# A change to a kernel

A Trainium2 kernel in raw Bass. Each change is traced through the code before it is run; then its result is given, and at the end why.

## The inputs

From the reference program:

~~~python
D_MODEL = 1024
BATCH = 1
SEQ = 512
DEPTH = 2
CHUNK = 64
N_EVEN = (DEPTH + 1) // 2
N_ODD = DEPTH // 2
LRU_WIDTH = 512
LRU_BLOCKS = 8
LRU_BLOCK = LRU_WIDTH // LRU_BLOCKS
LRU_CONV = 4
LRU_C = 8.0
SB_HEADS = 8
SB_HEAD_DIM = 64
SB_WIDTH = SB_HEADS * SB_HEAD_DIM
SB_QBLOCK = 128
EVEN_IN = 2 * LRU_WIDTH + 3 * SB_WIDTH
EVEN_MIX = LRU_WIDTH + SB_WIDTH
SW_HEADS = 16
SW_KV_HEADS = 4
SW_GROUPS = SW_HEADS // SW_KV_HEADS
SW_HEAD_DIM = 64
SW_WINDOW = 128
SW_WINDOW_CHUNKS = SW_WINDOW // CHUNK
ODD_IN = (SW_HEADS + 2 * SW_KV_HEADS) * SW_HEAD_DIM
ROPE_THETA = 10000.0
D_FF = 2816
FFN_CONV = 3
RMS_EPS = 1e-6
kernel_name = "hybrid_rglru_stickbreak_swa_convffn"
~~~

The reference program's inputs, by name, type and shape:

~~~text
x: float32 [1, 512, 1024]
positions: int32 [1, 512]
even_w_in: float32 [1, 1024, 2560]
even_conv_w: float32 [1, 4, 512]
even_conv_b: float32 [1, 512]
lru_w_a: float32 [1, 8, 64, 64]
lru_b_a: float32 [1, 8, 64]
lru_w_x: float32 [1, 8, 64, 64]
lru_b_x: float32 [1, 8, 64]
lru_lambda: float32 [1, 512]
even_w_out: float32 [1, 1024, 1024]
odd_w_qkv: float32 [1, 1024, 1536]
odd_sinks: float32 [1, 16]
odd_w_o: float32 [1, 1024, 1024]
ffn_w_up: float32 [2, 1024, 5632]
ffn_conv_w: float32 [2, 3, 5632]
ffn_conv_b: float32 [2, 5632]
ffn_w_down: float32 [2, 2816, 1024]
norm_mix_pre: float32 [2, 1024]
norm_mix_post: float32 [2, 1024]
norm_ffn_pre: float32 [2, 1024]
norm_ffn_post: float32 [2, 1024]
~~~

## The kernel

This version passes the check below. Parts that the changes do not touch are left out, as marked.

~~~python
from contextlib import ExitStack
import numpy as np
import concourse.bass as bass
from concourse import mybir
F32 = mybir.dt.float32
F32R = mybir.dt.float32r
BF16 = mybir.dt.bfloat16
I32 = mybir.dt.int32
ALU = mybir.AluOpType
ACT = mybir.ActivationFunctionType
AX = mybir.AxisListType
P = 128
T = 512
D = 1024
DT = D // P
TT = T // P
LRU = 512
LT = LRU // P
HD = 64
SB_HEADS = 8
PAIRS = SB_HEADS // 2
F = 2816
FT = F // P
CHUNK = 64
NCH = T // CHUNK
# ... lines 26 to 32 stand in the diff
WIDE_K = [(0, 4), (4, 8), (8, 12), (12, 16), (16, 20), (20, FT)]
WIDE_TAIL = 4
N_IN, N_OUT, N_UP, N_DOWN, N_QKV = 10, 4, FT, 4 * len(DOWN_K), 6
U_IN = 0
# ... lines 37 to 48 left out
V_CONVB, V_BA, V_BX, V_LAM = V_CONV + 16, V_CONV + 20, V_CONV + 24, V_CONV + 28
# ... lines 50 to 61 left out
U_V = U_QKV + 2
# ... lines 63 to 95 left out
def build(nc, io, out):
    es = ExitStack()
    def sem(name):
        return es.enter_context(nc.semaphore(name))
    base = (nc.sbuf_base + 31) // 32 * 32
    where = [base]
    def at(name, shape, dt, offset):
        return nc.alloc_sbuf_tensor_at(name, shape, dt, offset=offset)
# ... lines 104 to 110 left out
    def place(name, shape, dt):
        t = at(name, shape, dt, where[0])
        where[0] += size(shape, dt)
        return t
    w_raw, w_lo, w_hi = [], [], []
    for s in range(RING):
        w_lo.append(at(f"w_lo{s}", [P, UK, 2, P], F32R, where[0]))
        w_raw.append(place(f"w_raw{s}", [P, UK, 2, P], F32))
        w_hi.append(place(f"w_hi{s}", [P, UK, 2, P], F32R))
        where[0] += SLOT_PAD
    x = place("x", [P, DT, T], F32)
    m_at = where[0]
    m = at("m", [P, DT, T], F32, m_at)
    hx_hi = place("hx_hi", [P, DT, T], F32R)
    hx_lo_f32 = at("hx_lo_f32", [P, DT, T], F32, where[0])
    hx_lo = place("hx_lo", [P, DT, T], F32R)
# ... lines 127 to 134 stand in the diff
    narrow = place("narrow", [P, 10, 8], F32)
    std = place("std", [P, TT], F32)
    rcol = place("rcol", [P, TT], F32)
    sink = place("sink", [P, 8], F32)
    nsink = place("nsink", [P, 8], F32)
    sink_row = place("sink_row", [P, 16], F32)
    rbc = place("rbc", [P, T], F32)
    tables_at = where[0]
    cos_t = place("cos_t", [P, T], F32)
    sin_t = place("sin_t", [P, T], F32)
    sumsq_at = where[0]
# ... lines 146 to 153 stand in the diff
    begin_at(128)
    g0 = where[0]
    big0 = g0 + 320
    g_hi = place("g_hi", [P, FT, T], F32R)
    g_lo = place("g_lo", [P, FT, T], F32R)
    where[0] += big0 - g0
    assert where[0] <= nc.sbuf_usable_end, (where[0], nc.sbuf_usable_end)
    sq = [at(f"sq{b}", [P, T], F32, tmp0 + (0, 2, 3)[b] * T * 4) for b in range(3)]
    diag = at("diag", [P, TT, P], F32, tmp0 + T * 4)
    class big:
        at_ = big0
    def inbig(name, shape, dt):
        t = at(name, shape, dt, big.at_)
        big.at_ += size(shape, dt)
# ... lines 168 to 176 stand in the diff
    q_at = big.at_
# ... lines 178 to 196 stand in the diff
    ya_hi = at("ya_hi", [P, LT, T], F32R, big.at_)
    lru_a = at("lru_a", [P, LT, T], F32, big.at_)
    lru_r = inbig("lru_r", [P, LT, T], F32)
    ya_lo = at("ya_lo", [P, LT, T], F32R, big.at_)
    lru_i = inbig("lru_i", [P, LT, T], F32)
    gr = at("gr", [P, LT, T], F32, big.at_)
    xc_sw = at("xc_sw", [P, LT, T], F32, big.at_)
    lru_th = inbig("lru_th", [P, LT, T], F32)
    pos_i = at("pos_i", [P, T], I32, big.at_)
    assert big.at_ + T * 4 <= nc.sbuf_usable_end
    gate_w = at("gate_w", [P, 2, LT, P], F32, tables_at)
    ang, turns, angc = (at(n, [P, T], F32, big0 + (24 + i) * T * 4) for i, n in enumerate(("ang", "turns", "angc")))
    for layer in range(2):
        x_at = big0 + (1 + layer) * DT * T * 4
        w_lo.append(at(f"w_lo_x{layer}", [P, UK, 2, P], F32R, x_at))
        w_raw.append(at(f"w_raw_x{layer}", [P, UK, 2, P], F32, x_at))
# ... lines 213 to 222 left out
    big.at_ = big0
# ... lines 224 to 226 left out
    big.at_ = mix0
# ... lines 228 to 248 left out
    ps = es.enter_context(nc.psum_tensor("ps", [P, 8 * T], F32))
    def bank(b, n=1):
        return ps[:, T * b:T * (b + n)]
# ... lines 252 to 281 left out
        return n if n < 4 else 6 + n % 2
    def gate_bank(g):
        return bank(g % 3)
    SB_OUT = 3
# ... lines 286 to 293 stand in the diff
    w_loaded = [sem(f"w_loaded{s}") for s in range(RING + len(OWN_SLOT))]
    up_first = sem("up_first")
# ... lines 296 to 302 stand in the diff
        "sq_done", "sum_done", "ms_mm", "std_done", "rcol_done", "diag_done", "bc_mm", "rbc_done"))
    psq_done, psum_done, pms_mm, pstd_done, prcol_done, pdiag_done, pbc_mm = (sem(n) for n in (
        "psq_done", "psum_done", "pms_mm", "pstd_done", "prcol_done", "pdiag_done", "pbc_mm"))
    ahalf_mm, ahalf_evac = sem("ahalf_mm"), sem("ahalf_evac")
    psq_last = sem("psq_last")
    setup_v, setup_a = sem("setup_v"), sem("setup_a")
    xc_swapped = sem("xc_swapped")
    xc_center, xc_tap, gate_mm, gate_act, lru_act, lru_dve = (sem(n) for n in (
# ... lines 311 to 320 stand in the diff
    rope_raw, rope_tables, rope_cos, rope_mul, rope_done, v_shift, v_raw = (sem(n) for n in (
        "rope_raw", "rope_tables", "rope_cos", "rope_mul", "rope_done", "v_shift", "v_raw"))
    k_copied, sinkm_done = sem("k_copied"), sem("sinkm_done")
    s_mm, smax_done, negm_done, p_done, ex_done, sw_step, pn_done, pt_mm, pt_copied, o_mm = (sem(n) for n in (
        "s_mm", "smax_done", "negm_done", "p_done", "ex_done", "sw_step", "pn_done", "pt_mm", "pt_copied", "o_mm"))
    last_gain_in, xtok_mm, xtok_copied, mtok_mm, mtok_sq, mtok_done = (sem(n) for n in (
        "last_gain_in", "xtok_mm", "xtok_copied", "mtok_mm", "mtok_sq", "mtok_done"))
    tok_sum, tok_std, tok_rms, out_done, stored = (sem(n) for n in ("tok_sum", "tok_std", "tok_rms", "out_done", "stored"))
# ... lines 329 to 357 left out
    def piece_wait(engine, n, early, done):
        if n >= LAST_PIECE:
            engine.wait_ge(done, n - LAST_PIECE + 1)
        else:
            engine.wait_ge(early, n + 1)
    def load_piece(engine, n):
        u, ks = first_piece(n)
        engine.dma_start(w_raw[u][:, ks].rearrange("p k b n -> p k (b n)"), io["even_w_in"][4 + 2 * u][:, ks]).then_inc(first_in[n], 16)
    @block.sync
    def _(sp_):
        def slot_free(u, i=None, per=0):
            if i is not None:
                sp_.wait_ge(unit_done, i * per + (u - RING + 1))
            elif slot_before(u) >= 0:
                sp_.wait_ge(unit_done, slot_before(u) + 1)
        def load(u, src, dst=None):
            sp_.dma_start(w_raw[buffer(u)][:] if dst is None else dst, src).then_inc(w_loaded[slot(u)], 16)
# ... lines 375 to 378 left out
        def load_cols(u, w, c0):
            slot_free(u)
            load(u, cols(w, c0), whole(buffer(u)))
        w_in, w_qkv = io["even_w_in"], io["odd_w_qkv"]
        order = [1024, 1536, 2048, 0, 256, 1280, 1792, 2304, 512, 768]
        def load_x(i):
            sp_.dma_start(x[:, i, :], io["x_t"][P * i:P * i + P, :]).then_inc(x_loaded[i], 16)
        load_x(0)
        load_x(1)
        load_piece(sp_, 2)
        load_piece(sp_, 3)
        for q in (2, 4, 6):
            load_x(q)
            load_piece(sp_, 2 + q)
# ... lines 393 to 399 stand in the diff
        sp_.dma_start(sink_row[:], io["odd_sinks"][0:1, :].broadcast_to([P, 16])).then_inc(sink_in, 16)
        for g, name in enumerate(("lru_w_a", "lru_w_x")):
            wv = io[name][0].rearrange("(i a) c d -> a c i d", a=2)
            for a in range(2):
                r = HD * (a if g == 0 else 1 - a)
                sp_.dma_start(gate_w[r:r + HD, g, :, HD * a:HD * a + HD], wv[a]).then_inc(gates_in, 16)
        for u in range(3, N_IN):
            load_cols(u, w_in, order[u])
            if u == 8:
                sp_.wait_ge(xc_tap, 3 * LT)
                for a in range(2):
                    r = HD * (1 - a)
                    sp_.dma_start(xc_sw[r:r + HD], xc[HD * a:HD * a + HD]).then_inc(xc_swapped, 16)
        for layer in range(2):
            if layer == 1:
                def swap_halves(i):
                    for b in range(2):
                        sp_.wait_ge(rope_raw, 2 * i + b + 1)
                        for a in range(4):
                            c = a ^ 1
                            sp_.dma_start(rsw[i % 2][b][32 * a:32 * a + 32, :], rp[i % 2][b][32 * c:32 * c + 32, :]).then_inc(rope_sw[i % 2][b], 16)
# ... lines 421 to 426 left out
                sp_.wait_ge(rope_done, 4)
                for kv in range(KV):
                    a, b = kv % 2, 1 - kv % 2
                    sp_.dma_start(kk[HD * b:HD * b + HD, kv, :], kk[HD * a:HD * a + HD, kv, :]).then_inc(k_copied, 16)
                sp_.wait_ge(v_raw, 4)
                sp_.dma_start(v1s[0:64, 1:TT, :], v1[64:128, 0:TT - 1, :]).then_inc(v_shift, 16)
                sp_.dma_start(v1s[64:128, 1:TT, :], v1[0:64, 1:TT, :]).then_inc(v_shift, 16)
# ... lines 434 to 436 left out
                sp_.wait_ge(unit_done, U_QKV + N_QKV)
                load_cols(U_LAST_OUT, io["odd_w_o"], 768)
                sp_.wait_ge(rope_done, 12)
                sp_.dma_start(last_gain[:], io["norm_ffn_post"][1:2, :].broadcast_to([P, D])).then_inc(last_gain_in, 16)
            if layer == 0:
                for j in range(N_OUT):
                    if U_OUT[0] + j == U_OUT_END:
                        sp_.wait_ge(unit_done, N_IN)
# ... lines 445 to 449 left out
            if layer == 0:
                sp_.wait_ge(av_mm, PAIRS)
            else:
                sp_.wait_ge(o_mm, SW_STEPS)
# ... lines 454 to 477 left out
        for t in range(TT):
            for h in range(2):
                half = slice(h * D // 2, (h + 1) * D // 2)
                sp_.wait_ge(out_done, 2 * t + h + 1)
                sp_.dma_start(out[0, P * t:P * t + P, half], m_tok[:, t, half]).then_inc(stored, 16)
        sp_.wait_ge(stored, 16 * 2 * TT)
    @block.gpsimd
    def _(pool):
        def pre_norm(p):
            for i in range(1, DT):
                pool.wait_ge(sq_done, DT * p + i + 1)
                if i == 1:
                    pool.wait_ge(pms_mm, 2 * p)
                    ins = pool.tensor_tensor(sumsq[:], sq[0][:], sq[1][:], ALU.add)
                else:
                    pool.wait_ge(sum_done, pre_sums(p) + i - 1)
                    ins = pool.tensor_tensor(sumsq[:], sumsq[:], sq[i % 2][:], ALU.add)
                ins.then_inc(sum_done, 1)
        def whole_sums(bi, n):
            for i in range(1, n):
                pool.wait_ge(psq_done, post_squares(bi) + i + 1)
                if i == 1:
                    pool.wait_ge(ms_mm, bi + 1)
                    ins = pool.tensor_tensor(sumsq[:], sq[0][:], sq[1][:], ALU.add)
                else:
                    pool.wait_ge(psum_done, post_sums(bi) + i - 1)
                    ins = pool.tensor_tensor(sumsq[:], sumsq[:], sq[i % 3][:], ALU.add)
# ... lines 505 to 537 left out
    def _(act):
        def split_hi(u, k=UK, i=None, per=RING, cnt=0):
            s = slot(u)
            at_ = loaded_at(u)
            act.wait_ge(w_loaded[s], at_ if i is None else i * cnt + at_)
            act.activation(w_hi[buffer(u)][:, 0:k], w_raw[buffer(u)][:, 0:k], ACT.Copy).then_inc(w_hi_done, 1)
        def square(p, i, src):
# ... lines 545 to 548 left out
            act.activation(sq[i % 2][:], src, ACT.Square).then_inc(sq_done, 1)
        def root(p):
            act.wait_ge(ms_mm, p + 1)
            act.activation(std[:], bank(7)[:, 0:TT], ACT.Sqrt, scale=1.0 / D, bias=eps).then_inc(std_done, 1)
        def post_square(bi, q, src):
# ... lines 554 to 561 left out
            if q in (last_square(bi, 0), last_square(bi, 1)):
                act.activation(sq[q % 3][:, 0:HALF], src[:, 0:HALF], ACT.Square).then_inc(psq_done, 1)
                act.activation(sq[q % 3][:, HALF:T], src[:, HALF:T], ACT.Square).then_inc(psq_last, 1)
                return
            act.activation(sq[q % 3][:], src, ACT.Square).then_inc(psq_done, 1)
        def post_root(bi, h):
            act.wait_ge(pms_mm, 2 * bi + h + 1)
            act.activation(std[:, 2 * h:2 * h + 2], bank(7)[:, 2 * h:2 * h + 2], ACT.Sqrt, scale=1.0 / D, bias=eps).then_inc(pstd_done, 1)
        eps = narrow[:, 9, 0:1]
        def first_split_hi(n):
            u, ks = first_piece(n)
            act.wait_ge(first_in[n], 16)
            act.activation(w_hi[u][:, ks], w_raw[u][:, ks], ACT.Copy).then_inc(piece_signal(n, first_hi, w_hi_done), 1)
        def first_hx_hi(i):
            act.wait_ge(x_loaded[i], 16)
            act.activation(hx_hi[:, i, :], x[:, i, :], ACT.Identity, scale=gain(0, 0, i)).then_inc(hx_hi_done, 1)
        act.dma_start(vec[:, 0:16], io["vectors"][:, 0:16]).then_inc(pregain_in, 16)
# ... lines 579 to 600 left out
        act.activation(narrow[:, 1, 0:LT], narrow[:, 0, 0:LT], ACT.Exp, scale=-1.0).then_inc(setup_a, 1)
        def sines():
            act.wait_ge(setup_v, 3)
            act.activation(sin_t[:], ang[:], ACT.Sin).then_inc(setup_a, 1)
# ... lines 605 to 631 stand in the diff
        def center_tap(t):
            act.wait_ge(half_evac, 6 + t + 1)
            act.activation(xc[:, t, :], (ug, uv)[t % 2][:], ACT.Identity, scale=col(V_CONV + 12 + t),
                           bias=col(V_CONVB + t)).then_inc(xc_center, 1)
        def lru_gates():
            for t in range(LT):
                for b, (dst, bias) in enumerate(((lru_r, V_BA), (lru_i, V_BX))):
                    act.wait_ge(gate_mm, 2 * t + b + 1)
                    act.activation(dst[:, t, :], gate_bank(2 * t + b), ACT.Sigmoid, bias=col(bias + t)).then_inc(gate_act, 1)
            act.wait_ge(setup_v, 2)
# ... lines 642 to 662 stand in the diff
            if p == 2:
                lru_decays()
# ... lines 665 to 671 stand in the diff
                sb_out(0)
                center_tap(3)
            if p == 1:
                split_hi(8)
                sb_out(1)
# ... lines 677 to 685 stand in the diff
        for t in (0, 2):
# ... lines 687 to 693 stand in the diff
        split_hi(U_OUT_END)
        sines()
        def whole_squares(bi, i, u):
# ... lines 697 to 708 left out
        def half_out(bi, h, j, u):
            i = 3 if bi == 1 else 1 + j
            half_square(bi, h, j, u)
            act.activation(m[:, 2 * i:2 * i + 2, tokens_of(h)], halves(out_half_bank(u, h)),
                           ACT.Copy).then_inc(group_evac if h else ahalf_evac, 1)
        def raw(i):
# ... lines 715 to 718 left out
            for b in range(2):
                act.activation(halves(rp[i % 2][b][:]), out_tile(u, group_banks(group_of(u)), b), ACT.Copy,
                               scale=SCALE if i else 1.0).then_inc(rope_raw, 1)
        def boundary(bi, which, layer, last, splits):
            def hi(h, i):
                act.wait_ge(x_new, 2 * DT * bi + DT * h + i + 1)
                act.activation(hx_hi[:, i, tokens_of(h)], x[:, i, tokens_of(h)], ACT.Identity,
                               scale=gain(which, layer, i)).then_inc(hx_hi_done, 1)
# ... lines 727 to 756 left out
        def ffn_up(layer, j, u, i=None):
# ... lines 758 to 762 left out
            act.activation(cg[:], ug[:], ACT.Identity, scale=col(ffn_vec(layer, 2, j)), bias=col(ffn_vec(layer, 3, j))).then_inc(center, 1)
            act.wait_ge(group_evac, evacuated(g) if i is None else i * RING + evacuated(g))
            if i is not None or j or layer:
                act.wait_ge(g_ready, f)
            act.activation(cv[:], uv[:], ACT.Identity, scale=col(ffn_vec(layer, 2, j + FT)), bias=col(ffn_vec(layer, 3, j + FT))).then_inc(center, 1)
# ... lines 768 to 773 left out
            act.activation(tile_(g_hi, j), cv[:], ACT.Copy).then_inc(g_hi_done, 1)
# ... lines 775 to 830 left out
        for t in range(TT):
            c0 = T * group_banks(group_of(U_V)) + 256 * t
# ... lines 833 to 877 left out
    def _(dve):
        def split_lo(u, k=UK, i=None):
            s = buffer(u)
            dve.wait_ge(w_hi_done, u + 1 if i is None else i * RING + (u + 1))
            dve.tensor_tensor(w_lo[s][:, 0:k], w_raw[s][:, 0:k], w_hi[s][:, 0:k], ALU.subtract).then_inc(w_lo_done, 1)
        def split_lo_part(u, k0, k1):
            s = buffer(u)
            dve.wait_ge(w_hi_done, u + 1)
            ins = dve.tensor_tensor(w_lo[s][:, k0:k1], w_raw[s][:, k0:k1], w_hi[s][:, k0:k1], ALU.subtract)
            if k1 == UK:
                ins.then_inc(w_lo_done, 1)
        def split_columns(u):
            s = buffer(u)
            dve.wait_ge(w_hi_done, u + 1)
            for b, done in enumerate((up_first, w_lo_done)):
                dve.tensor_tensor(w_lo[s][:, :, b], w_raw[s][:, :, b], w_hi[s][:, :, b], ALU.subtract).then_inc(done, 1)
        def inverse_rms(p):
# ... lines 895 to 899 left out
            for t in range(TT):
                ins = dve.tensor_scalar(diag[:, t, :], ident, rcol[:, t:t + 1], None, ALU.mult)
            ins.then_inc(diag_done, 1)
        def post_inverse(bi, h):
# ... lines 904 to 906 left out
            for t in (2 * h, 2 * h + 1):
                ins = dve.tensor_scalar(diag[:, t, :], ident, rcol[:, t:t + 1], None, ALU.mult)
            ins.then_inc(pdiag_done, 1)
# ... lines 910 to 914 left out
        def first_split_lo(n):
            u, ks = first_piece(n)
            piece_wait(dve, n, first_hi, w_hi_done)
            dve.tensor_tensor(w_lo[u][:, ks], w_raw[u][:, ks], w_hi[u][:, ks], ALU.subtract).then_inc(piece_signal(n, first_lo, w_lo_done), 1)
        def first_hx_lo(i):
            dve.wait_ge(hx_hi_done, i + 1)
            dve.scalar_tensor_tensor(out=hx_lo[:, i, :], in0=x[:, i, :], scalar=gain(0, 0, i), in1=hx_hi[:, i, :],
                                     op0=ALU.mult, op1=ALU.subtract).then_inc(hx_ready, 1)
        def first_sum(i):
            dve.wait_ge(sq_done, i + 1)
            if i == 1:
                ins = dve.tensor_tensor(sumsq[:], sq[0][:], sq[1][:], ALU.add)
            else:
                dve.wait_ge(sum_done, i - 1)
                ins = dve.tensor_tensor(sumsq[:], sumsq[:], sq[i % 2][:], ALU.add)
            ins.then_inc(sum_done, 1)
# ... lines 931 to 939 left out
        for i in range(2, DT):
# ... lines 941 to 943 left out
            if i % 2 == 0:
                first_split_lo(3 + i)
            if i >= 3:
# ... lines 947 to 957 stand in the diff
        split_lo(2)
        inverse_rms(0)
        spread(0)
        chain = sem("setup_chain")
        made = [0]
        def step(ins):
            made[0] += 1
            ins.then_inc(chain, 1)
            dve.wait_ge(chain, made[0])
        def rotary_angles():
            c1 = 6.28125
            c2 = float(np.float32(np.int64((2 * np.pi - c1) * 2 ** 20) / 2.0 ** 20))
            c3 = float(2 * np.pi - c1 - c2)
            magic = 12582912.0
            pi = float(np.nextafter(np.float32(np.pi), np.float32(0)))
            dve.wait_ge(pos_in, 16)
# ... lines 974 to 983 left out
        def softplus_lambda():
# ... lines 985 to 991 left out
            for k in (15, 13, 11, 9, 7, 5, 3):
                step(dve.scalar_tensor_tensor(out=q, in0=q, scalar=1.0 / k, in1=s2, op0=ALU.add, op1=ALU.mult))
            step(dve.scalar_tensor_tensor(out=q, in0=q, scalar=1.0, in1=s, op0=ALU.add, op1=ALU.mult))
            step(dve.tensor_scalar(s, vec[:, V_LAM:V_LAM + LT], -1.0, 0.0, ALU.mult, ALU.max))
            step(dve.scalar_tensor_tensor(out=q, in0=q, scalar=2.0, in1=s, op0=ALU.mult, op1=ALU.add))
            step(dve.tensor_scalar(plam[:], q, 8.0, None, ALU.mult))
            dve.tensor_scalar(nlam[:], q, -8.0, None, ALU.mult).then_inc(setup_v, 1)
        def rotary_signs():
            dve.wait_ge(setup_a, 3)
            step(dve.tensor_scalar(sin_t[:], sin_t[:], rope_sign, None, ALU.mult))
            dve.wait_ge(sink_in, 16)
            v = sink_row[:].rearrange("p (k g h) -> p g k h", g=2, h=2)
# ... lines 1004 to 1028 stand in the diff
        def half_done(n):
            if n % 2:
                dve.wait_ge(unit_done, n // 2 + 1)
            else:
                dve.wait_ge(half_mm, n // 2 + 1)
        def evac_q(n, t):
            half_done(n)
            dve.tensor_tensor(qT[:, t, :], bank(half_bank(n)), rbc[:], ALU.mult).then_inc(half_evac, 1)
        def evac_k(n, t):
            half_done(n)
            dve.scalar_tensor_tensor(out=kT[t][:], in0=bank(half_bank(n)), scalar=SCALE, in1=rbc[:],
                                     op0=ALU.mult, op1=ALU.mult).then_inc(half_evac, 1)
        def evac_v(n, c0):
            half_done(n)
            for t in (2 * (n % 2), 2 * (n % 2) + 1):
                ins = dve.tensor_scalar(v0[:, t, c0:c0 + 256], bank(half_bank(n))[:, 256 * (t % 2):256 * (t % 2) + 256], rcol[:, t:t + 1], None, ALU.mult)
            ins.then_inc(half_evac, 1)
# ... lines 1046 to 1050 left out
        def taps(t):
            dve.wait_ge(xc_center, t + 1)
            for s in range(1, 4):
                if s > 1:
                    dve.wait_ge(xc_tap, 3 * t + s - 1)
                dve.scalar_tensor_tensor(out=xc[:, t, s:], in0=(ug, uv)[t % 2][:, 0:T - s], scalar=col(V_CONV + 4 * (3 - s) + t),
                                         in1=xc[:, t, s:], op0=ALU.mult, op1=ALU.add).then_inc(xc_tap, 1)
# ... lines 1058 to 1074 left out
            evac(n)
        softplus_lambda()
        split_lo(3)
        evac(4)
# ... lines 1079 to 1093 stand in the diff
                taps(1)
                split_lo(5)
                split_lo(6)
                evac(8)
# ... lines 1098 to 1101 left out
            if p == 1:
                split_lo(7)
                split_lo(8)
                evac(12)
                sb_out(1)
                evac(13)
# ... lines 1108 to 1122 stand in the diff
                evac(17)
                for t in range(LT):
# ... lines 1125 to 1131 stand in the diff
        for t in (0, 2):
            dve.wait_ge(ya_hi_done, t // 2 + 1)
            dve.tensor_tensor(ya_lo[:, t:t + 2], xc[:, t:t + 2], ya_hi[:, t:t + 2], ALU.subtract).then_inc(ya_ready, 1)
        sb_out(3)
# ... lines 1136 to 1142 stand in the diff
            for b in range(2):
                dve.wait_ge(psq_done, post_squares(bi) + 2 * i + b + 1)
                ins = dve.tensor_copy(m[:, 2 * i + b, :], bank(group_banks(group_of(u)) + b))
            ins.then_inc(group_evac, 1)
        def last_half_a_sum(bi):
            q = last_square(bi, 0)
            for b, squared in enumerate((psq_done, psq_last)):
                dve.wait_ge(squared, 2 * bi + 1 if b else post_squares(bi) + q + 1)
                dve.wait_ge(psum_done, post_sums(bi) + 5 + b)
                dve.tensor_tensor(sumsq[:, 0:HALF], sumsq[:, 0:HALF], sq[q % 3][:, tokens_of(b)], ALU.add).then_inc(psum_done, 1)
# ... lines 1153 to 1158 left out
        def boundary(bi, post, pre, last, splits):
# ... lines 1160 to 1170 left out
            def add(h, i):
                dve.wait_ge(post_t, 2 * DT * bi + DT * h + i + 1)
                dve.tensor_tensor(x[:, i, tokens_of(h)], x[:, i, tokens_of(h)], bank(6 + h)[:, HALF:T], ALU.add).then_inc(x_new, 1)
            def lo(h, i):
                dve.wait_ge(hx_hi_done, DT + 2 * DT * bi + DT * h + i + 1)
                dve.scalar_tensor_tensor(out=hx_lo[:, i, tokens_of(h)], in0=x[:, i, tokens_of(h)], scalar=gain(*pre, i),
                                         in1=hx_hi[:, i, tokens_of(h)], op0=ALU.mult, op1=ALU.subtract).then_inc(hx_ready, 1)
# ... lines 1178 to 1202 left out
        def ffn_up(layer, j, u, i=None):
# ... lines 1204 to 1206 left out
            dve.wait_ge(unit_done, u + 1 if i is None else i * RING + (u + 1))
# ... lines 1208 to 1211 left out
            for s in (1, 2):
                for b, (src, dst) in enumerate(((ug, cg), (uv, cv))):
# ... lines 1214 to 1217 left out
                    dve.scalar_tensor_tensor(out=dst[:, s:], in0=src[:, 0:T - s], scalar=col(ffn_vec(layer, 2 - s, j + FT * b)),
                                             in1=dst[:, s:], op0=ALU.mult, op1=ALU.add).then_inc(tapped, 1)
# ... lines 1220 to 1229 left out
        def token_gains(half, t):
# ... lines 1231 to 1244 left out
            for h in range(2):
                part = slice(h * D // 2, (h + 1) * D // 2)
# ... lines 1247 to 1282 left out
        def rope_finish(i):
            u = ROPE_UNITS[i]
            r, sw = rp[i % 2], rsw[i % 2]
            for b in range(2):
                src = out_tile(u, group_banks(group_of(u)), b)
                dve.wait_ge(rope_sw[i % 2][b], 64 * (i // 2 + 1))
                if i == 0:
                    ins = dve.tensor_tensor(halves(r[b][:]), src, halves(cos_t[:]), ALU.mult)
                else:
                    ins = dve.scalar_tensor_tensor(out=halves(r[b][:]), in0=src, scalar=SCALE, in1=halves(cos_t[:]),
# ... lines 1293 to 1368 left out
    def _(pe):
# ... lines 1370 to 1443 left out
        def spread(n):
            pe.wait_ge(diag_done, n + 1)
            pe.matmul(bank(6 if n else 4), ones, diag[:].rearrange("p t c -> p (t c)"), start=True, stop=True).then_inc(bc_mm, 1)
# ... lines 1447 to 1469 left out
        def unit(u, src, i=None, hooks=None):
# ... lines 1471 to 1473 left out
            columns(u, range(UK), src, group_banks(g), signal_first=src is y, hooks=hooks).then_inc(unit_done, 1)
# ... lines 1475 to 1486 left out
        def half(n, between=None):
            u, b = n // 2, n % 2
            dst = bank(half_bank(n))
            if n == 5:
                pe.wait_ge(std_done, 1)
            if n >= 6:
                pe.wait_ge(half_evac, n - 1)
            unit_ready(u)
            if u in (2, 7):
                for t in (2 * b, 2 * b + 1):
                    tt = slice(P * t, P * t + P)
                    for k in range(UK):
                        if between:
                            between(UK * (t % 2) + k)
                        r = [w[buffer(u)][:, k].rearrange("p b n -> p (b n)") for w in (w_hi, w_lo)]
                        last = three(dst[:, 256 * (t % 2):256 * (t % 2) + 256], hx_hi[:, k, tt], hx_lo[:, k, tt], r[0], r[1], k == 0, k == UK - 1)
            else:
                for k in range(UK):
                    last = three(dst, *weights(u, k, b), hx_hi[:, k, :], hx_lo[:, k, :], k == 0, k == UK - 1)
                    if k == UK - 1:
                        last.then_inc(unit_done if b else half_mm, 1)
                    if between:
                        between(k)
                return
            last.then_inc(unit_done if b else half_mm, 1)
        def sb_z(p):
            pe.wait_ge(half_evac, (4, 4, 13, 14)[p])
            if p:
# ... lines 1515 to 1556 stand in the diff
                pe.wait_ge(gates_in, 64)
                pe.wait_ge(xc_tap, 3 * LT)
                pe.wait_ge(xc_swapped, 32)
            else:
                pe.wait_ge(gate_act, 2 * t - 1)
            for g, src in enumerate((xc, xc_sw)):
                for a in range(2):
                    rows = slice(HD * (a if g == 0 else 1 - a), HD * (a if g == 0 else 1 - a) + HD)
                    cols = slice(HD * a, HD * a + HD)
                    last = pe.matmul(gate_bank(2 * t + g)[cols, :], gate_w[rows, g, t, cols], src[rows, t, :], start=True, stop=True)
                last.then_inc(gate_mm, 1)
        def lru_gates(k):
            t = {0: 0, 2: 1, 3: 2, 4: 3}.get(k)
            if t is not None:
# ... lines 1571 to 1585 left out
        def out_half(layer, j, h, k, first, last):
            u = U_OUT[layer] + j
            hi, lo = mixer_out(layer, k)
            for b in range(2):
                dst = out_half_bank(u, h)[:, tokens_of(b)]
                ins = three(dst, *weights(u, k, b), hi[:, tokens_of(h)], lo[:, tokens_of(h)], first and b == 0, last and b == 1)
            return ins
        def down_half(u, h, k, k0):
            for b in range(2):
                dst = bank(group_banks(group_of(u)) + h)[:, tokens_of(b)]
                ins = three(dst, *weights(u, k - k0, b), g_hi[:, k, tokens_of(h)], g_lo[:, k, tokens_of(h)],
                            k == 0 and b == 0, k == FT - 1 and b == 1)
            return ins
        def first_half(u, h, k):
            for b in range(2):
                dst = bank(group_banks(group_of(u)) + h)[:, tokens_of(b)]
                ins = three(dst, *weights(u, k, b), hx_hi[:, k, tokens_of(h)], hx_lo[:, k, tokens_of(h)], k == 0 and b == 0,
                            k == UK - 1 and b == 1)
# ... lines 1604 to 1610 stand in the diff
        half(4, first_norm)
        half(5)
# ... lines 1613 to 1623 stand in the diff
        unit_ready(U_OUT[0])
# ... lines 1625 to 1635 stand in the diff
        pe.wait_ge(yb_ready, 4)
        out_whole(0, [7], end=True)
        def out_halves(layer):
            bi = 2 * layer
# ... lines 1640 to 1774 left out
        def sw_scores(s):
# ... lines 1776 to 1782 left out
            for c in range(4):
                kw = sw_kw(s, c)
                k0 = max(CHUNK * (4 * hf + c - 1), 0)
                for h in range(2):
                    rows = slice(HD * h, HD * h + HD)
# ... lines 1788 to 1893 left out
_VECTORS = ["norm_mix_pre", "norm_mix_post", "norm_ffn_pre", "norm_ffn_post", "even_conv_w", "even_conv_b",
            "lru_b_a", "lru_b_x", "lru_lambda"]
def _vectors(inputs):
    rows = [inputs[name].reshape(-1, P) for name in _VECTORS]
    for layer in range(2):
# ... lines 1899 to 1910 stand in the diff
    return c
def _by_columns(w, n=2 * P):
    d, c = w.shape
# ... lines 1914 to 1920 left out
def kernel(**inputs):
# ... lines 1922 to 1924 left out
    arrays, io = {}, {}
    laid_out = {"consts": _consts(), "vectors": _vectors(inputs), "x_t": inputs["x"][0].T, **_weights(inputs)}
    for name in _INS + list(laid_out):
        a = np.ascontiguousarray(laid_out[name] if name in laid_out else inputs[name])
        arrays[f"in_{name}"] = a
        io[name] = nc.dram_tensor(f"in_{name}", a.shape, mybir.dt.from_np(a.dtype), kind="ExternalInput").ap()
# ... lines 1931 to 1934 left out
~~~

## The check

Each version is built for the chip and then run in the instruction-level simulator with its race detector on. The run must end, and the outputs must be finite and agree with the reference within bounds. A version can fail by a data race, a semaphore race, a deadlock, NaN or inf, wrong values, a read of memory that it has not written, or a refusal by the build. The simulator fills memory that was never written with NaN and refuses most reads of bytes that still belong to an earlier tile. The race detector takes semaphore waits and drains, with what follows from them, as order. Queue order serves between TensorE's matmuls and transposes, except in the row-tile case below; on another engine it does not order a compute instruction's write after an earlier compute instruction's read, whatever the distance. It also counts as data races, when nothing orders them, two engines on one PSUM bank and 32-partition quadrant, reads included; two matmuls from different row tiles of one tiling mode into one bank and quadrant; and two Pool instructions in which different Q7 cores both read or both write the same 16 partitions, the cores being counted from each operand's start partition. A wait on an engine's compute instruction covers its earlier compute instructions. Most reads of SBUF or PSUM bytes last written under another tensor's name are refused, padding included.

## Change 1, to the kernel above

~~~diff
--- before.py
+++ after.py
@@ -26,7 +26,6 @@
 KV = 4
 EPS = 1e-6
 SCALE = HD ** -0.5
-MASKED = -1e30
 RING = 3
 UK = 8
 DOWN_K = [(0, 8), (8, 16), (16, FT)]
@@ -127,8 +126,7 @@
     const = place("const", [P, 2 * P + 2], F32)
     ident, ones = (const[:, P * i:P * i + P] for i in range(2))
     inv_freq, rope_sign = const[:, 2 * P:2 * P + 1], const[:, 2 * P + 1:2 * P + 2]
-    const_r = place("const_r", [P, 4 * P], F32R)
-    tri_r, ones_r, ident_r, mask_r = (const_r[:, P * i:P * i + P] for i in range(4))
+    nearest = place("nearest", [P, T], F32)
     vec = place("vec", [P, V_ROWS0 + 2 * V_ROWSF], F32)
     nlam = place("nlam", [P, LT], F32)
     plam = place("plam", [P, LT], F32)
@@ -146,8 +144,6 @@
     sumsq = place("sumsq", [P, T], F32)
     tmp0 = where[0]
     ug = place("ug", [P, T], F32)
-    tri_mask = at("tri_mask", [P, 2 * P], F32, where[0])
-    tri, mask = (tri_mask[:, P * i:P * i + P] for i in range(2))
     uv = place("uv", [P, T], F32)
     cg = place("cg", [P, T], F32)
     cv = place("cv", [P, T], F32)
@@ -168,9 +164,8 @@
         assert big.at_ <= where[0], name
         return t
     SPAN = sum(T - P * j for j in range(TT))
-    TAIL = 3 * P
-    def block_at(j, q):
-        return {0: 0, 1: T, 2: 2 * T}[q - j] + P * j if q - j < 3 else T + TAIL
+    ROWS_AT = {3: 0, 2: T, 0: 2 * T - P, 1: 2 * T}
+    KEYS_AT = {j: ROWS_AT[TT - 1 - j] for j in range(TT)}
     yb_hi = inbig("yb_hi", [P, LT, T], F32R)
     yb_lo = inbig("yb_lo", [P, LT, T], F32R)
     v0 = inbig("v0", [P, TT, LRU], F32)
@@ -178,19 +173,9 @@
     qT = inbig("qT", [P, LT, T], F32)
     K_AT = [big.at_, sumsq_at, tmp0 + 2 * T * 4, tmp0 + 3 * T * 4]
     kT = [inbig("kT0", [P, T], F32), sumsq] + [at(f"kT{2 + i}", [P, T], F32, tmp0 + (2 + i) * T * 4) for i in range(2)]
-    sp, sp_lo, sp_hi, z_s = [], [], [], []
-    for e in range(2):
-        sp_lo.append(at(f"sp_lo{e}", [P, SPAN], F32R, big.at_))
-        sp.append(inbig(f"sp{e}", [P, SPAN], F32))
-        z_s.append(at(f"z_s{e}", [P, SPAN], F32, big.at_))
-        sp_hi.append(inbig(f"sp_hi{e}", [P, SPAN], F32R))
-    tail, tail_lo, tail_hi = [], [], []
-    for h in range(SB_HEADS):
-        p = h // 2
-        here = q_at + p * T * 4 if h % 2 == 0 else K_AT[p]
-        tail.append(at(f"tail{h}", [P, TAIL], F32, here))
-        tail_lo.append(at(f"tail_lo{h}", [P, TAIL], F32R, here))
-        tail_hi.append(at(f"tail_hi{h}", [P, TAIL], F32R, big0 + (h % 2) * LT * T * 4 + p * T * 4))
+    sig = [inbig(f"sig{e}", [P, 2 * SPAN], F32) for e in range(2)]
+    keep, taken = ([t[:, SPAN * i:SPAN * i + SPAN] for t in sig] for i in range(2))
+    w_keys = keep
     warm = at("warm", [P, HALF], F32, big0)
     lru0 = big.at_
     xc = inbig("xc", [P, LT, T], F32)
@@ -286,8 +271,8 @@
     def sb_set(h):
         return 3 * (h % 2)
     warm_ready = sem("warm_ready")
-    const_in, vec_in, pos_in, gates_in, sink_in = (sem(n) for n in (
-        "const_in", "vec_in", "pos_in", "gates_in", "sink_in"))
+    const_in, nearest_in, vec_in, pos_in, gates_in, sink_in = (sem(n) for n in (
+        "const_in", "nearest_in", "vec_in", "pos_in", "gates_in", "sink_in"))
     x_loaded = [sem(f"x_loaded{i}") for i in range(DT)]
     first_in = [sem(f"first_in{n}") for n in range(10)]
     first_hi, first_lo, pregain_in = sem("first_hi"), sem("first_lo"), sem("pregain_in")
@@ -296,7 +281,6 @@
     w_hi_done, w_lo_done, unit_done, group_evac = (sem(n) for n in (
         "w_hi_done", "w_lo_done", "unit_done", "group_evac"))
     half_mm, half_evac = sem("half_mm"), sem("half_evac")
-    consts_cast = sem("consts_cast")
     hx_hi_done, hx_ready, post_t, x_new, m_first = (sem(n) for n in (
         "hx_hi_done", "hx_ready", "post_t", "x_new", "m_first"))
     sq_done, sum_done, ms_mm, std_done, rcol_done, diag_done, bc_mm, rbc_done = (sem(n) for n in (
@@ -311,10 +295,8 @@
         "xc_center", "xc_tap", "gate_mm", "gate_act", "lru_act", "lru_dve"))
     y_hi_done, y_ready = sem("y_hi_done"), sem("y_ready")
     ya_hi_done, ya_ready, yb_hi_done, yb_ready = (sem(n) for n in ("ya_hi_done", "ya_ready", "yb_hi_done", "yb_ready"))
-    z_mm, abs_done, exp_done, ln_done, sp_done, sp_hi_done, sp_lo_done = (sem(n) for n in (
-        "z_mm", "abs_done", "exp_done", "ln_done", "sp_done", "sp_hi_done", "sp_lo_done"))
-    cum_mm, w_done, av_mm = (sem(n) for n in ("cum_mm", "w_done", "av_mm"))
-    tail_sum, tail_done, tail_hi_done, tail_lo_done = (sem(n) for n in ("tail_sum", "tail_done", "tail_hi_done", "tail_lo_done"))
+    z_mm, sig_done, left_done, w_done, w_turned, w_copied, av_mm, lru_sq = (sem(n) for n in (
+        "z_mm", "sig_done", "left_done", "w_done", "w_turned", "w_copied", "av_mm", "lru_sq"))
     scaled, center, tapped, gelu_done, prod_done, g_hi_done, g_ready = (sem(n) for n in (
         "scaled", "center", "tapped", "gelu_done", "prod_done", "g_hi_done", "g_ready"))
     rope_sw = [[sem(f"rope_swapped{i}{b}") for b in range(2)] for i in range(2)]
@@ -393,7 +375,7 @@
             load_piece(sp_, 3 + q)
             load_x(q + 1)
         sp_.dma_start(const[:], io["consts"][:, 0:2 * P + 2]).then_inc(const_in, 16)
-        sp_.dma_start(tri_mask[:], io["consts"][:, 2 * P + 2:4 * P + 2]).then_inc(const_in, 16)
+        sp_.dma_start(nearest[:], io["consts"][:, 2 * P + 2:]).then_inc(nearest_in, 16)
         sp_.dma_start(vec[:, 16:], io["vectors"][:, 16:]).then_inc(vec_in, 16)
         load_cols(2, w_in, order[2])
         sp_.dma_start(pos_i[:], io["positions"][0:1, :].broadcast_to([P, T])).then_inc(pos_in, 16)
@@ -605,27 +587,16 @@
             act.activation(cos_t[:], angc[:], ACT.Sin).then_inc(setup_a, 1)
         def z_of(h):
             return bank(sb_set(h), 3)[:, 0:SPAN]
-        def sb_softplus(h):
+        def sb_sigmoids(h):
             act.wait_ge(z_mm, h // 2 + 1)
             if h >= 2:
-                act.wait_ge(cum_mm, h - 1)
-            t = sp[h % 2]
-            act.activation(t[:], z_of(h), ACT.Abs).then_inc(abs_done, 1)
-            act.wait_ge(abs_done, h + 1)
-            act.activation(t[:], t[:], ACT.Exp, scale=-1.0).then_inc(exp_done, 1)
-            act.wait_ge(exp_done, h + 1)
-            act.activation(t[:], t[:], ACT.Ln, bias=1.0).then_inc(ln_done, 1)
-        def sb_hi(h):
-            act.wait_ge(sp_done, h + 1)
-            if h >= 2:
+                act.wait_ge(w_turned, h - 1)
                 act.wait_ge(av_mm, h // 2)
-            act.activation(sp_hi[h % 2][:], sp[h % 2][:], ACT.Copy).then_inc(sp_hi_done, 1)
-        def sb_tail_hi(h):
-            act.wait_ge(tail_done, h + 1)
-            act.activation(tail_hi[h][:], tail[h][:], ACT.Copy).then_inc(tail_hi_done, 1)
-        def sb_weights(h):
-            act.wait_ge(cum_mm, h + 1)
-            act.activation(z_s[h % 2][:], z_of(h), ACT.Exp).then_inc(w_done, 1)
+            act.activation(taken[h % 2], z_of(h), ACT.Sigmoid)
+            act.activation(keep[h % 2], z_of(h), ACT.Sigmoid, scale=-1.0).then_inc(sig_done, 1)
+        def sb_copy(h):
+            act.wait_ge(w_turned, h + 1)
+            act.activation(w_keys[h % 2], z_of(h), ACT.Copy).then_inc(w_copied, 1)
         def sb_out(p):
             act.wait_ge(av_mm, p + 1)
             act.activation(yb_hi[:, p, :], bank(SB_OUT), ACT.Copy).then_inc(yb_hi_done, 1)
@@ -642,21 +613,20 @@
             act.wait_ge(gate_act, 2 * LT)
             for t in range(LT):
                 act.activation(lru_th[:, t, :], lru_r[:, t, :], ACT.Tanh, scale=plam[:, t:t + 1]).then_inc(lru_act, 1)
-            act.preload_act_table_set("natural_log_exp_and_others")
         def lru_decays():
             act.wait_ge(lru_act, LT)
             for t in range(LT):
                 act.activation(lru_a[:, t, :], lru_r[:, t, :], ACT.Exp, scale=nlam[:, t:t + 1]).then_inc(lru_act, 1)
-        act.preload_act_table_set("natural_log_exp_and_others")
+            act.wait_ge(lru_act, 2 * LT)
+            act.wait_ge(lru_dve, 1)
+            act.activation(xc[:], lru_a[:], ACT.Square).then_inc(lru_sq, 1)
+        act.preload_act_table_set("sigmoid_and_others")
         act.wait_ge(vec_in, 16)
         split_hi(3)
         split_hi(4)
         for p in range(PAIRS):
             for e in range(2):
-                sb_softplus(2 * p + e)
-            for e in range(2):
-                sb_hi(2 * p + e)
-                sb_tail_hi(2 * p + e)
+                sb_sigmoids(2 * p + e)
             if p == 0:
                 center_tap(0)
                 center_tap(1)
@@ -665,7 +635,7 @@
             elif p < 2:
                 split_hi(5 + 2 * p)
             for e in range(2):
-                sb_weights(2 * p + e)
+                sb_copy(2 * p + e)
             if p == 0:
                 split_hi(6)
                 center_tap(2)
@@ -677,9 +647,9 @@
                 lru_gates()
             if p == 2:
                 split_hi(9)
-                act.wait_ge(lru_dve, 3)
+                act.wait_ge(lru_dve, 2)
                 act.activation(lru_th[:], lru_th[:], ACT.Sqrt).then_inc(lru_act, 1)
-                act.preload_act_table_set("natural_log_exp_and_others")
+                act.preload_act_table_set("sigmoid_and_others")
                 sb_out(2)
                 split_hi(10)
         split_hi(11)
@@ -687,7 +657,7 @@
             act.wait_ge(half_evac, 2 * N_IN - 2 + t)
             act.activation(gr[:, t:t + 2], gr[:, t:t + 2], ACT.Gelu_apprx_tanh).then_inc(lru_act, 1)
         for t in (0, 2):
-            act.wait_ge(lru_dve, 4 + LT + 1 + t // 2)
+            act.wait_ge(lru_dve, 3 + LT + 1 + t // 2)
             act.activation(ya_hi[:, t:t + 2], xc[:, t:t + 2], ACT.Copy).then_inc(ya_hi_done, 1)
         sb_out(3)
         split_hi(12)
@@ -947,11 +917,7 @@
                 first_sum(i - 2)
         for i in (DT - 2, DT - 1):
             first_sum(i)
-        dve.wait_ge(const_in, 32)
-        dve.tensor_scalar(tri_r[:], tri, -1.0, None, ALU.mult)
-        dve.tensor_scalar(ones_r[:], ones, -1.0, None, ALU.mult)
-        dve.tensor_copy(ident_r[:], ident)
-        dve.tensor_copy(mask_r[:], mask).then_inc(consts_cast, 1)
+        dve.wait_ge(const_in, 16)
         dve.wait_ge(vec_in, 16)
         lam = vec[:, V_LAM:V_LAM + LT]
         dve.scalar_tensor_tensor(out=narrow[:, 0, 0:LT], in0=lam, scalar=-1.0, in1=lam, op0=ALU.mult, op1=ALU.max).then_inc(setup_v, 1)
@@ -1004,25 +970,20 @@
             for g in range(2):
                 step(dve.tensor_copy(sink[64 * g:64 * g + 64, :].rearrange("p (h k) -> p k h", h=2), v[64 * g:64 * g + 64, g]))
             step(dve.tensor_scalar(nsink[:], sink[:], -1.0, None, ALU.mult))
-        def z_of(h):
-            return bank(sb_set(h), 3)[:, 0:SPAN]
-        def sb_softplus(h):
-            dve.wait_ge(ln_done, h + 1)
-            t = sp[h % 2]
-            dve.scalar_tensor_tensor(out=t[:], in0=z_of(h), scalar=0.0, in1=t[:], op0=ALU.max, op1=ALU.add).then_inc(sp_done, 1)
-        def sb_lo(h):
-            dve.wait_ge(sp_hi_done, h + 1)
-            dve.wait_ge(tail_done, h + 1)
-            dve.tensor_tensor(sp_lo[h % 2][:], sp[h % 2][:], sp_hi[h % 2][:], ALU.subtract).then_inc(sp_lo_done, 1)
-        def sb_tail(h):
-            t = sp[h % 2]
-            dve.wait_ge(sp_done, h + 1)
-            dve.tensor_tensor(tail[h][:, 0:2 * P], t[:, T + P:T + TAIL], t[:, 2 * P:T], ALU.add).then_inc(tail_sum, 1)
-            dve.wait_ge(tail_sum, h + 1)
-            dve.tensor_tensor(tail[h][:, 2 * P:TAIL], t[:, 2 * T + P:SPAN], tail[h][:, P:2 * P], ALU.add).then_inc(tail_done, 1)
-        def sb_tail_lo(h):
-            dve.wait_ge(tail_hi_done, h + 1)
-            dve.tensor_tensor(tail_lo[h][:], tail[h][:], tail_hi[h][:], ALU.subtract).then_inc(tail_lo_done, 1)
+        def left_of(h, q):
+            a = T * sb_set(h) + ROWS_AT[q]
+            return ps[:, a:a + P * (q + 1)]
+        def sb_weights(h):
+            dve.wait_ge(sig_done, h + 1)
+            if h == 0:
+                dve.wait_ge(nearest_in, 16)
+            for q in (3, 2, 0, 1):
+                n, a = P * (q + 1), ROWS_AT[q]
+                ins = dve.tensor_tensor_scan(out=left_of(h, q)[:, ::-1], data0=sig[h % 2][:, a + 1:a + 1 + n][:, ::-1],
+                                             data1=nearest[:, T - n:T][:, ::-1], initial=0.0, op0=ALU.mult, op1=ALU.max)
+            ins.then_inc(left_done, 1)
+            dve.wait_ge(left_done, h + 1)
+            dve.tensor_tensor(taken[h % 2], bank(sb_set(h), 3)[:, 0:SPAN], taken[h % 2], ALU.mult).then_inc(w_done, 1)
         def sb_out(p):
             dve.wait_ge(yb_hi_done, p + 1)
             dve.tensor_tensor(yb_lo[:, p, :], bank(SB_OUT), yb_hi[:, p, :], ALU.subtract).then_inc(yb_ready, 1)
@@ -1079,15 +1040,9 @@
         split_lo(4)
         evac(5)
         for p in range(PAIRS):
-            sb_softplus(2 * p)
-            sb_tail(2 * p)
+            sb_weights(2 * p)
             evac(6 + 4 * p)
-            sb_softplus(2 * p + 1)
-            sb_lo(2 * p)
-            sb_tail_lo(2 * p)
-            sb_tail(2 * p + 1)
-            sb_lo(2 * p + 1)
-            sb_tail_lo(2 * p + 1)
+            sb_weights(2 * p + 1)
             evac(7 + 4 * p)
             if p == 0:
                 taps(0)
@@ -1108,15 +1063,12 @@
                 dve.wait_ge(gate_act, 2 * LT)
                 dve.tensor_tensor(lru_i[:], lru_i[:], xc[:], ALU.mult).then_inc(lru_dve, 1)
             if p == 2:
-                dve.wait_ge(lru_act, 2 * LT)
-                dve.wait_ge(lru_dve, 1)
-                dve.tensor_tensor(xc[:], lru_a[:], lru_a[:], ALU.mult).then_inc(lru_dve, 1)
-                dve.wait_ge(lru_dve, 2)
+                dve.wait_ge(lru_sq, 1)
                 dve.scalar_tensor_tensor(out=lru_th[:], in0=xc[:], scalar=1.0, in1=lru_th[:], op0=ALU.add, op1=ALU.mult).then_inc(lru_dve, 1)
                 split_lo(9)
                 dve.wait_ge(lru_act, 2 * LT + 1)
                 dve.tensor_tensor(lru_i[:], lru_i[:], lru_th[:], ALU.mult).then_inc(lru_dve, 1)
-                dve.wait_ge(lru_dve, 4)
+                dve.wait_ge(lru_dve, 3)
                 evac(16)
                 sb_out(2)
                 split_lo(10)
@@ -1125,7 +1077,7 @@
                     dve.tensor_tensor_scan(out=xc[:, t, :], data0=lru_a[:, t, :], data1=lru_i[:, t, :], initial=0.0,
                                            op0=ALU.mult, op1=ALU.add).then_inc(lru_dve, 1)
         split_lo(11)
-        dve.wait_ge(lru_dve, 4 + LT)
+        dve.wait_ge(lru_dve, 3 + LT)
         for t in (0, 2):
             dve.wait_ge(lru_act, 2 * LT + 2 + t // 2)
             dve.tensor_tensor(xc[:, t:t + 2], xc[:, t:t + 2], gr[:, t:t + 2], ALU.mult).then_inc(lru_dve, 1)
@@ -1136,7 +1088,6 @@
         split_lo(12)
         split_lo(U_OUT_END)
         dve.wait_ge(av_mm, PAIRS)
-        dve.wait_ge(cum_mm, SB_HEADS)
         rotary_angles()
         rotary_signs()
         def m_copy(bi, i, u):
@@ -1515,42 +1466,32 @@
                 pe.wait_ge(yb_ready, p)
             if p == 2:
                 pe.wait_ge(gate_act, 2 * LT)
-            for j, q in [(j, j + n) for n in range(TT) for j in range(TT - n)]:
+            for q in (3, 2, 0, 1):
                 for e in range(2):
                     rows = slice(HD * e, HD * e + HD)
-                    c0 = T * sb_set(e) + block_at(j, q)
-                    pe.matmul(ps[:, c0:c0 + P], kT[p][rows, P * j:P * j + P], qT[rows, p, P * q:P * q + P],
-                              start=j == 0 and q < 3, stop=False, skip_group_check=True)
-            for e in range(2):
-                last = pe.matmul(bank(sb_set(e)).rearrange("p (j c) -> p j c", c=P), ident_r[:],
-                                 mask_r[:].unsqueeze(1).broadcast_to([P, TT, P]), start=False, stop=False, skip_group_check=True)
+                    c0 = T * sb_set(e) + ROWS_AT[q]
+                    last = pe.matmul(ps[:, c0:c0 + P * (q + 1)], qT[rows, p, P * q:P * q + P], kT[p][rows, 0:P * (q + 1)],
+                                     start=q > 0, stop=q < 2, skip_group_check=True)
             last.then_inc(z_mm, 1)
-        def sb_cum(h):
-            z = ps[:, T * sb_set(h):T * sb_set(h) + SPAN]
-            for part, done in ((sp_hi[h % 2], sp_hi_done), (sp_lo[h % 2], sp_lo_done)):
-                pe.wait_ge(done, h + 1)
-                for c, n in ((0, T), (T, T), (2 * T, 2 * P)):
-                    pe.matmul(z[:, c:c + n], tri_r[:], part[:, c:c + n], start=False, stop=c == 0 and part is sp_lo[h % 2],
-                              skip_group_check=True)
-                pe.matmul(z[:, T:T + TAIL], ones_r[:], part[:, P:T], start=False, stop=False, skip_group_check=True)
-            pe.wait_ge(tail_lo_done, h + 1)
-            for part in (tail_hi[h], tail_lo[h]):
-                pe.matmul(z[:, 2 * T:SPAN], ones_r[:], part[:, 0:2 * P], start=False, stop=part is tail_lo[h], skip_group_check=True)
-                last = pe.matmul(z[:, T + TAIL:2 * T], ones_r[:], part[:, 2 * P:TAIL], start=False, stop=part is tail_lo[h], skip_group_check=True)
-            last.then_inc(cum_mm, 1)
-        def weights_of(e, j, q0, q1):
-            if q1 - q0 == 1:
-                return z_s[e][:, block_at(j, q0):block_at(j, q0) + P]
-            return z_s[e][:].rearrange("p (m c) -> p m c", c=P)[:, j:j + TT * (q1 - q0 - 1) + 1:TT]
+        def sb_turn(h):
+            pe.wait_ge(w_done, h + 1)
+            c0 = T * sb_set(h)
+            for j in range(TT):
+                for q in range(j, TT):
+                    c = c0 + KEYS_AT[j] + P * (q - j)
+                    last = pe.transpose(ps[:, c:c + P], taken[h % 2][:, ROWS_AT[q] + P * j:ROWS_AT[q] + P * j + P], ident)
+            last.then_inc(w_turned, 1)
+        def turn_at(h, at):
+            return lambda k: sb_turn(h) if k == at else None
         def sb_av(p):
-            pe.wait_ge(w_done, 2 * p + 2)
+            pe.wait_ge(w_copied, 2 * p + 2)
             if p in (0, 2):
                 pe.wait_ge(half_evac, 6 if p == 0 else 16)
-            for j, q0, q1 in ((0, 0, 3), (0, 3, 4), (1, 1, 4), (2, 2, 4), (3, 3, 4)):
+            for j in range(TT):
                 for e in range(2):
                     c = HD * (2 * p + e)
-                    last = pe.matmul(bank(SB_OUT)[HD * e:HD * e + HD, P * q0:P * q1], v0[:, j, c:c + HD], weights_of(e, j, q0, q1),
-                                     start=j == q0 == 0, stop=j == TT - 1, skip_group_check=True)
+                    last = pe.matmul(bank(SB_OUT)[HD * e:HD * e + HD, P * j:T], v0[:, j, c:c + HD],
+                                     w_keys[e][:, KEYS_AT[j]:KEYS_AT[j] + T - P * j], start=j == 0, stop=j == TT - 1, skip_group_check=True)
             last.then_inc(av_mm, 1)
         def lru_gate(t):
             if t == 0:
@@ -1604,7 +1545,7 @@
             return ins
         def first_norm(n):
             if n == 3:
-                pe.wait_ge(consts_cast, 1)
+                pe.wait_ge(const_in, 16)
                 mean_square(0)
             if n == 9:
                 spread(0)
@@ -1613,11 +1554,9 @@
         for p in range(PAIRS):
             sb_z(p)
             half(6 + 4 * p)
-            half(7 + 4 * p)
-            sb_cum(2 * p)
-            sb_cum(2 * p + 1)
+            half(7 + 4 * p, turn_at(2 * p, (4, 4, 9, 6)[p]))
             if p < 3:
-                half(8 + 4 * p)
+                half(8 + 4 * p, turn_at(2 * p + 1, 2))
                 sb_av(p)
                 half(9 + 4 * p, lru_gates if p == 1 else None)
         ready, rest = [4, 5, 6], [0, 1, 2, 3, 7]
@@ -1625,11 +1564,14 @@
         pe.wait_ge(half_evac, 2 * N_IN)
         pe.wait_ge(yb_ready, 3)
         out_whole(0, ready, first=True)
-        sb_av(3)
+        sb_turn(SB_HEADS - 1)
         unit_ready(U_OUT[0] + 1)
+        pe.wait_ge(w_copied, SB_HEADS - 1)
         for h in range(2):
             for k in ready:
                 out_half(0, 1, h, k, k == ready[0], False)
+            if h == 0:
+                sb_av(3)
         for t in (0, 2):
             pe.wait_ge(ya_ready, t // 2 + 1)
             out_whole(0, [t, t + 1])
@@ -1899,12 +1841,11 @@
         rows += [inputs["ffn_conv_w"][layer].reshape(-1, P), inputs["ffn_conv_b"][layer].reshape(-1, P)]
     return np.concatenate(rows).T
 def _consts():
-    c = np.zeros((P, 4 * P + 2), np.float32)
+    c = np.zeros((P, 2 * P + 2 + T), np.float32)
     s, t = np.arange(P)[:, None], np.arange(P)[None, :]
     c[:, 0:P] = s == t
     c[:, P:2 * P] = 1.0
-    c[:, 2 * P + 2:3 * P + 2] = s >= t
-    c[:, 3 * P + 2:4 * P + 2] = np.where(s >= t, MASKED, 0.0)
+    c[:, 2 * P + 2:] = np.arange(T) == T - P - 1 + s
     half = HD // 2
     c[:, 2 * P] = (10000.0 ** (-np.arange(half) / half)).astype(np.float32)[np.arange(P) % half]
     c[:, 2 * P + 1] = np.where(np.arange(P) % HD < half, -1.0, 1.0)
~~~

### Trace

**1. The diff, hunk by hunk.**
- MASKED, `const_r` and `tri_mask` go; `nearest` [P,T] F32 takes `const_r`'s 2048 bytes per partition.
- `ROWS_AT`/`KEYS_AT` replace `block_at`. `sig[e]` [P, 2*SPAN] replaces sp/sp_hi/z_s; tails go. `keep`, `taken`, `w_keys` are views.
- Semaphores: `nearest_in`, `sig_done`, `left_done`, `w_turned`, `w_copied`, `lru_sq` come; softplus, cum and tail ones go.
- Sync: consts split into `const` and `nearest`.
- ACT: two Sigmoids and a Copy per head; Square of `lru_a`; table preloads; `lru_dve` counts down by one.
- DVE: `const_in` 16; scan plus multiply per head; `lru_dve` renumbered; `cum_mm` wait removed before `rotary_angles`.
- PE: z as [query, key]; `sb_turn` inside `half`; new `sb_av`; `sb_av(3)` moved into the out loop.
- `_consts` widened to 2P+2+T.

**2. Layout.** SPAN = 512+384+256+128 = 1280. Rows: q3 0..512, q2 512..896, q0 896..1024, q1 1024..1280. Each lies in one bank, with no overlap. KEYS_AT gives j0 0 (512), j1 512 (384), j2 1024 (256), j3 896 (128): again a tiling of 1280. `sig` takes 2·2560·4 bytes, as sp plus sp_hi did, so the later addresses stay.

**3. z matmuls.** Output is 128 queries by up to 512 keys, K=64 rows. In bank 1, q2 has `start=True` and q0 comes next with `start=False`; q2's start cleared the whole bank's bits, so q0 overwrites, as the Trainium skill's PSUM page states for clear bits. q1 starts bank 2. Missing stop on q3 and q2: `last_mm` has no effect on hardware, and the group check is skipped. Row tiles 0 and 64 write banks 0–2 and 3–5 respectively, never the same bank.

**4. Is the weight mathematics the old strict mask?** `nearest` is 1 at column T-P-1+s. The slice T-n:T, n=P(q+1), puts it at n-P-1+s = Pq+s-1, the key just before the query. For q=0, s=0 column 383 is outside 384..512, so row zero stays 0, matching "key >= query masked". The reversed scan gives left[i] = max(keep[i+1]·left[i+1], nearest[i]): 0 after the query, 1 at query-1, then the product of later keeps. That is the stick-breaking weight with `taken`.

**5. The shifted read `a+1:a+1+n`.** For q1 it is 1025..1281; column 1280 is the first of `taken`, inside the same tensor. For q3 column 512 belongs to q2's row. Both are written by the Sigmoids before `sig_done`, whose wait covers the earlier `taken` Sigmoid. The values are finite and multiplied by the initial 0. No NaN arises.

**6. Legality.** The scan reads two SBUF inputs from partition 0 and writes fp32 PSUM. The multiply has one PSUM input. Transposes are F32 to F32 with `ident`. Reversed slices need step -1; the engine's modes admit -1, and the printed lines do not show the slicer, so no fault can rest on it.

**7. Ordering of one head.** ACT reads z, `sig_done`; DVE scans over z, waits `left_done` h+1 (last scan covers the others), multiplies, `w_done`; PE transposes over the same bank after `w_done`; ACT copies after `w_turned` into `keep`, whose scan readers finished before `w_done`. Could the next pair overwrite early? `sb_sigmoids(2)` waits `w_turned` 1 and `av_mm` 1; h=7 waits 6 and 3. The transpose's read of `taken` and av's read of `keep` are both covered.

**8. Bank reuse.** Bank 3 is both z of odd heads and SB_OUT. `sb_av(p)` waits `w_copied` 2p+2, so ACT's read of head 2p+1 is over. `sb_z(p+1)` waits `yb_ready`, and banks 0–5 were already waited for by `sb_av(p)`. Gate matmuls in banks 0–2 run in half 13, after `sb_av(1)`; `sb_z(2)` waits `gate_act` 8. Even and odd heads on different engines sit in disjoint banks; halves use 6 and 7.

**9. Does each turn fire once?** p=0: half 7 (u=3), k=4; p=1: half 11 (u=5), 4; p=2: half 15 (u=7), index 9 of 0..15 via `UK * (t % 2) + k`; p=3: half 19, 6. Odd heads: halves 8, 12, 16 at 2; head 7 explicitly. Eight turns.

**10. Deadlock, first trip.** Half 7 waits `half_evac` 6, met by evac(5); turn 0 needs `w_done` 1. Half 8 needs evac(6), which DVE does before `sb_weights(1)`; turn 1 then needs `w_done` 2. ACT: center_tap(1) needs evac(7), split_hi(5), copies, split_hi(6). DVE's split_lo(6) follows copy 1, which follows half 8's turn; half 8 needs only unit 4, split earlier. No cycle.

**11. Middle and last trips.** p=2: ACT does Sigmoids 4 and 5, decays, Square (needs `lru_dve` 1 from p=1), copies, split_hi(9). DVE reaches `lru_sq` after evac(15), and half 16 needs evac(14): satisfied. p=3: ACT copy 7 waits turn 7, which follows `out_whole` on unit 10, split during p=2. PE's `unit_ready` for unit 11 then needs ACT's split_hi(11), right after copy 7, and DVE's split_lo(11), after evac(19). It proceeds.

**12. lru counts.** Now 1 = lru_i·xc, 2 = lru_th, 3 = lru_i·lru_th, then 4..7 scans, 8 and 9 products. ACT waits 2 for Sqrt, then 8 and 9; DVE waits 3 and 7. All agree. Square writes xc after `lru_dve` 1, which followed `gate_act` 8 and so the gate matmuls and swap DMAs. Removed `lru_act` 8 on DVE is carried by `lru_sq`. Scans into xc follow `lru_dve` 3.

**13. Removed waits.** `const_in` 32 splits into 16 and `nearest_in`, waited for at h=0. PE's `consts_cast` becomes `const_in` 16 for `ones`; the internals of `mean_square` are left out. `cum_mm` before `rotary_angles`: ang, turns, angc lie at units 24–26, inside sig1 (22–27). `av_mm` 4 follows turn 7 in PE order and copy 7 through `w_copied`, so all users are done.

**14. The out tail.** `out_half` h=0 now runs after `w_copied` 7 and, through `unit_ready` for unit 11, after `split_hi(11)`, which follows copy 7, so ACT's read of head 7 in banks 3–5 is over. `out_half_bank` is left out. If its h=0 bank lies in 0–2 or 6–7 the line closes it; nothing printed places it in 3–5. h=1 follows `sb_av(3)`, hence `w_copied` 8.

**15. Tables.** Exp now runs without a preload, as Gelu does in printed code; the skill says the back end inserts needed loads.

**16. Weighing.** No printed line yields a fault. The riskiest new access is the transposes over z's bank, closed by `pe.wait_ge(w_done, h + 1)` and, for later reuse, `pe.wait_ge(w_copied, 2 * p + 2)`. The residual doubts are the hidden out bank and the reversed slices. The forecast is a pass.

Verdict before the run: it passes the check (chance of passing: 80 in 100).

### Result

The version passed the check. It also gave the right result on a Trainium2 chip.

## Why change 1 passed

A near version read memory that it had not written, or went out of bounds:

~~~text
RuntimeError: Attempt to read data for sbuf tensor keep_next0_95 (id: 52) accessed memory that's potentially conflicting with
  - keep0_97 (line 102, 
~~~

From that version to this one:

~~~diff
--- before.py
+++ after.py
@@ -174,10 +174,7 @@
     K_AT = [big.at_, sumsq_at, tmp0 + 2 * T * 4, tmp0 + 3 * T * 4]
     kT = [inbig("kT0", [P, T], F32), sumsq] + [at(f"kT{2 + i}", [P, T], F32, tmp0 + (2 + i) * T * 4) for i in range(2)]
-    keep, keep_next, taken, w_keys = [], [], [], []
-    for e in range(2):
-        keep_next.append(at(f"keep_next{e}", [P, SPAN + 8], F32, big.at_))
-        w_keys.append(at(f"w_keys{e}", [P, SPAN], F32, big.at_))
-        keep.append(inbig(f"keep{e}", [P, SPAN], F32))
-        taken.append(inbig(f"taken{e}", [P, SPAN], F32))
+    sig = [inbig(f"sig{e}", [P, 2 * SPAN], F32) for e in range(2)]
+    keep, taken = ([t[:, SPAN * i:SPAN * i + SPAN] for t in sig] for i in range(2))
+    w_keys = keep
     warm = at("warm", [P, HALF], F32, big0)
     lru0 = big.at_
@@ -596,9 +593,9 @@
                 act.wait_ge(w_turned, h - 1)
                 act.wait_ge(av_mm, h // 2)
-            act.activation(taken[h % 2][:], z_of(h), ACT.Sigmoid)
-            act.activation(keep[h % 2][:], z_of(h), ACT.Sigmoid, scale=-1.0).then_inc(sig_done, 1)
+            act.activation(taken[h % 2], z_of(h), ACT.Sigmoid)
+            act.activation(keep[h % 2], z_of(h), ACT.Sigmoid, scale=-1.0).then_inc(sig_done, 1)
         def sb_copy(h):
             act.wait_ge(w_turned, h + 1)
-            act.activation(w_keys[h % 2][:], z_of(h), ACT.Copy).then_inc(w_copied, 1)
+            act.activation(w_keys[h % 2], z_of(h), ACT.Copy).then_inc(w_copied, 1)
         def sb_out(p):
             act.wait_ge(av_mm, p + 1)
@@ -983,9 +980,9 @@
             for q in (3, 2, 0, 1):
                 n, a = P * (q + 1), ROWS_AT[q]
-                ins = dve.tensor_tensor_scan(out=left_of(h, q)[:, ::-1], data0=keep_next[h % 2][:, a + 1:a + 1 + n][:, ::-1],
+                ins = dve.tensor_tensor_scan(out=left_of(h, q)[:, ::-1], data0=sig[h % 2][:, a + 1:a + 1 + n][:, ::-1],
                                              data1=nearest[:, T - n:T][:, ::-1], initial=0.0, op0=ALU.mult, op1=ALU.max)
             ins.then_inc(left_done, 1)
             dve.wait_ge(left_done, h + 1)
-            dve.tensor_tensor(taken[h % 2][:], bank(sb_set(h), 3)[:, 0:SPAN], taken[h % 2][:], ALU.mult).then_inc(w_done, 1)
+            dve.tensor_tensor(taken[h % 2], bank(sb_set(h), 3)[:, 0:SPAN], taken[h % 2], ALU.mult).then_inc(w_done, 1)
         def sb_out(p):
             dve.wait_ge(yb_hi_done, p + 1)
~~~

The place most easily broken is the shifted read in `sb_weights`. It takes `sig[h % 2][:, a + 1:a + 1 + n]`, one column to the right of the row's keeps. For q=1, a=1024 and n=256, so it covers columns 1025..1280, and column 1280 is the first of `taken`. Here `keep` and `taken` are slices of one tensor, `sig = [inbig(f"sig{e}", [P, 2 * SPAN], F32) for e in range(2)]`. Both Sigmoids therefore write under the name that the scan reads, and `dve.wait_ge(sig_done, h + 1)` covers both: the increment sits on the second, and a wait on an engine's compute instruction covers its earlier compute instructions. The extra column is finite and meets `initial=0.0`.

The near version wrote `keep[h % 2][:]` and `taken[h % 2][:]` and read the same addresses through `keep_next`, a third tensor of SPAN + 8 columns. Its message names that pair: a read of `keep_next0` conflicting with `keep0`. The rest is cut off; the reader is likely the first scan, q=3, columns 1..512. The deciding rule is the check's: most reads of bytes last written under another tensor's name are refused. The addresses and values were the same, so the chip would likely not mind (not run).

The trace in hindsight. Step 5 decided it: "column 1280 is the first of `taken`, inside the same tensor", with both writers before `sig_done`. It did not state the name rule that makes "the same tensor" matter, and step 16 ranked the transposes as the riskiest access instead of this read. Steps 2, 9 and 12 hold: the rows tile 1280 columns, the eight turns fire once each, and `lru_dve` runs 1 to 9.

Step 14 rested on the left-out `out_half_bank`, step 13 partly on the hidden `mean_square`, and step 6 on an unseen slicer. The result settles that the build accepts the reversed slices and the race detector finds no conflict in the out bank; the chip run separately gave right values.

To carry over. When a change reads a window that straddles two buffers, check that all its bytes were last written under the tensor name the read uses; slices of one allocation meet this check, and an overlapping alias tensor that did not itself last write those bytes does not.
